# Transformer block with gated recurrent attention and grouped top-two expert routing

A Trainium2 kernel in Tile, and a series of changes to it. Each change is traced through the code, then its result is given.

The kernel takes 1024 tokens of width 1024 in eight tiles of 128 rows. Per-head attention results and sigmoid gates go to `num_d` and `sig_d` in DRAM; `mixed` multiplies them, `project` applies the output projection with the residual, and `logits`, `select` and `first_tokens` route tokens to sixteen experts. fp32 operands are split into a hi and a lo F32R tile, and the main products accumulate hi·hi, hi·lo and lo·hi in PSUM. In the projection loop `project`, `logits`, `first_tokens` and the transposes of `mixed` run as Python generators advanced a few steps at a time, and `tc.manual_schedule` keeps the PE instructions in code order. The other engines are ordered by the scheduler from tile accesses, and a tile waits for a free slot of its tag in its pool.

## The inputs

The reference program's inputs, by name, type and shape:

~~~text
x: float32 [1, 1024, 1024]
p: float32 [1, 1, 1024, 256]
ln1_g: float32 [1, 1024]
ln1_b: float32 [1, 1024]
ln2_g: float32 [1, 1024]
ln2_b: float32 [1, 1024]
mlstm_w_in: float32 [1, 1024, 3080]
mlstm_conv: float32 [1, 4, 1024]
mlstm_gate_b: float32 [1, 8]
mlstm_norm_g: float32 [1, 1024]
mlstm_w_out: float32 [1, 1024, 1024]
gla_w_in: float32 [0, 1024, 3088]
gla_w_a2: float32 [0, 16, 512]
gla_b_a: float32 [0, 512]
gla_norm_g: float32 [0, 1024]
gla_w_out: float32 [0, 1024, 1024]
hgrn_w_in: float32 [0, 1024, 4096]
hgrn_lb: float32 [1, 1024]
hgrn_norm_g: float32 [0, 1024]
hgrn_w_out: float32 [0, 1024, 1024]
router_w: float32 [1024, 16]
router_b: float32 [16]
exp_w_gate: float32 [1, 16, 1024, 512]
exp_w_up: float32 [1, 16, 1024, 512]
exp_w_down: float32 [1, 16, 512, 1024]
ple_w_proj: float32 [1, 256, 1024]
ple_w_gate: float32 [1, 1024, 1024]
~~~

## The kernel

This version passes the check below. Parts that the changes do not touch are left out, as marked.

~~~python
import math
from contextlib import ExitStack
from functools import partial
import numpy as np
import concourse.bacc as bacc
import concourse.bass as bass
import concourse.tile as tile
from concourse import mybir
from concourse.bass_utils import run_bass_kernel_spmd
F32 = mybir.dt.float32
F32R = mybir.dt.float32r
BF = mybir.dt.bfloat16
I32 = mybir.dt.int32
AF = mybir.ActivationFunctionType
ALU = mybir.AluOpType
AX = mybir.AxisListType
PSUM = bass.MemoryType.PSUM
DRAM = bass.MemoryType.DRAM
T = 1024
D = 1024
NT = T // 128
ND = D // 128
H = 4
DK = 128
DV = 256
NE = 16
DE = 512
NF = DE // 128
PLE = 256
EPS = 1e-5
ALPHA = 2.0 ** 0.25
KSCALE = DK ** -0.5
BIG = 1.0e38
NMINI = 8
OVER = 128 * NE + 64 * NMINI
NOVER = 16
ORDER = [r for p in zip(range(NMINI), range(NMINI, NE)) for r in p] + list(range(NE - NMINI, NMINI))
POOL_SHARE = 4
POOL_PHASE = 0
EARLY = 6
RATE = 2
THM = 5
MAN = lambda E: {E.Activation, E.DVE, E.Pool}
PRE = 300
YS = 1
PRZ = 200
EG = 'GG'
EU = 'VG'
NPP = 0
PR = 300
PR1 = 200
ZB = 4
IAT = 1
TH = 1
TV = 1
ADG = 1
ZG = (1, 2, 3, 4, 5, 6, 7)
HS, HV, HG = 1024, 1024, 1024
NB = dict(xg=2, xt=2, ht=2, yo=2, e=2)
def trunk(ctx, tc, io, out):
    nc = tc.nc
    V, S, G, PE, SP = nc.vector, nc.scalar, nc.gpsimd, nc.tensor, nc.sync
    def pool(name, bufs=1, **kw):
        return tc.tile_pool(name=name, bufs=bufs, **kw)
    def f32(ap):
        return ap.bitcast(F32)
    CONV = [None]
    MM = []
    def split(hi, lo, src, eng=None):
        n = src.shape[-1]
        part = lambda a, i, w: a[..., i:i + w] if w < n else a
        eng = eng or V
        wh = HS if n == 2048 else n
        wl = (HV if eng is V else HG) if n == 2048 else n
        for i in range(0, n, wh):
            CONV[0] = S.activation(part(hi, i, wh), part(src, i, wh), AF.Copy)
        for i in range(0, n, wl):
            ins = eng.tensor_tensor(part(lo, i, wl), part(src, i, wl), part(f32(hi), i, wl), op=ALU.subtract)
        return ins
    def product(ps, terms, start=True, stop=True):
        n = len(terms)
        for i, (a, b) in enumerate(terms):
            ins = PE.matmul(ps, a, b, start=start and i == 0, stop=stop and i == n - 1)
        MM.append(ins.ins)
    const = ctx.enter_context(pool("const"))
    dram = ctx.enter_context(tc.tile_pool(name="dram", bufs=1, space=DRAM))
    num_d = dram.tile([NT, 128, H, DV], F32, name="num_d")
    sig_d = dram.tile([NT, 128, H, DV], F32, name="sig_d")
    row_d = dram.tile([2, H, T], F32, name="row_d")
    x1_d = dram.tile([T, D], F32, name="x1_d")
    y_d = dram.tile([OVER + 128 * NOVER, D], F32, name="y_d")
    cm = const.tile([128, 3, 128], F32, name="cm")
    ident, tri, mpos = cm[:, 0], cm[:, 1], cm[:, 2]
    identr = const.tile([128, 128], F32R, name="identr")
    onec = const.tile([128, 4], F32, name="onec")
    epsc = const.tile([128, 1], F32, name="epsc")
    epsa = const.tile([128, 1], F32, name="epsa")
    SPC = const.tile([128, H, NT, 4], F32, name="spc")
    den, ssq, hs, flo = (SPC[:, :, :, i] for i in range(4))
    rt = const
    slot = rt.tile([128, 2, NT], I32, name="slot")
    wtk = rt.tile([128, 2, NT], F32, name="wtk")
    val = rt.tile([128, NE, NT], F32, name="val")
    slf = rt.tile([128, 2, NT], F32, name="slf")
    rid = rt.tile([128, NE], I32, name="rid")
    trips = rt.tile([128, 1], I32, name="trips")
    obase = rt.tile([128, NE], F32, name="obase")
    oend = rt.tile([128, NE], F32, name="oend")
    c16 = rt.tile([128, 3, NE], F32, name="c16")
    io16, io16r, keyb = c16[:, 0], c16[:, 1], c16[:, 2]
    val0 = rt.tile([128, NT], F32, name="val0")
    slots1 = rt.tile([128, 192], BF, name="slots1")
    tokid = rt.tile([128, NT, 2], BF, name="tokid")
    pcol = rt.tile([128, 1], F32, name="pcol")
    trb = rt.tile([128, 2, 128], BF, name="trb")
    rb = rt.tile([128, NE], F32, name="rb")
    LG = rt.tile([128, NT, NE], F32, name="LG")
    cur = rt.tile([128, 2], F32, name="cur")
    skip = rt.tile([128, 1], F32, name="skip")
    SC = rt.tile([128, NT, NE], F32, name="SC")
    OH = rt.tile([128, 2, NT, NE], F32, name="OH")
    AB = rt.tile([128, NE, NT], BF, name="AB")
    RS = rt.tile([128, NE, NT], BF, name="RS")
    def routing_constants(p):
        s192 = p.tile([128, 1056], F32, name="s192", tag="wr", bufs=3)[:, :192]
        tk0 = p.tile([128, 1056], F32, name="tk0", tag="wr", bufs=3)[:, :2 * NT].rearrange("p (c i) -> p c i", c=NT)
# ... lines 127 to 139 left out
    with ExitStack() as pa:
        xpool = pa.enter_context(pool("xT"))
        wpool = pa.enter_context(pool("wA"))
        pmm = pa.enter_context(pool("pmm", bufs=3, space=PSUM))
        pr = ExitStack()
        rp = pr.enter_context(pool("rec", bufs=2, side="right"))
# ... lines 146 to 148 left out
        sel = rp.tile([128, NT, 128], F32, name="sel", tag="wb", bufs=2)[:H, :H]
        taps = rp.tile([128, 2 * H, 4], F32, name="taps", bufs=1)
        gbias = rp.tile([128, 2 * H], F32, name="gbias", bufs=1)
        XH = [xpool.tile([128, ND, 512], F32R, name=f"xh{i}") for i in range(2)]
        XL = [xpool.tile([128, ND, 512], F32R, name=f"xl{i}") for i in range(2)]
        def load_x(half, k2):
            raw = rp.tile([128, T], F32, name="xr", tag="qk", bufs=4)
            SP.dma_start(raw, io["xt"][half, k2])
            for k in (2 * k2, 2 * k2 + 1):
                split(XH[half][:, k], XL[half][:, k], raw[:, 512 * (k % 2):512 * (k % 2) + 512])
        def load_w(src, n):
            raw = wpool.tile([128, 1056], F32, name="wr", tag="wr", bufs=3)[:, :n]
            SP.dma_start(raw, src)
            hi = wpool.tile([128, 1056], F32R, name="wh", tag="wh", bufs=4)[:, :n]
            lo = wpool.tile([128, 1056], F32R, name="wl", tag="wl", bufs=4)[:, :n]
            split(hi, lo, raw)
            return hi, lo
        QK = {}
        def qk_units(*us, first=False):
            w, z = {}, {}
            for u in us:
                w[u] = [p.rearrange("p (k c) -> p k c", k=ND) for p in load_w(io["wqk"][u], ND * 128)]
                z[u] = rp.tile([128, T + 3], F32, name="z")
                G.memset(z[u][:, 0:3], 0.0)
            for half in range(2):
                ps = {u: pmm.tile([128, 512], F32, name="mm") for u in us}
                for k in range(ND):
                    if first and k % 2 == 0:
                        load_x(half, k // 2)
                    for u in us:
                        wh, wl = w[u]
                        product(ps[u], [(wh[:, k], XH[half][:, k]), (wh[:, k], XL[half][:, k]),
                                        (wl[:, k], XH[half][:, k])], k == 0, k == ND - 1)
                for u in us:
                    S.activation(z[u][:, 3 + 512 * half:515 + 512 * half], ps[u], AF.Copy)
            for u in us:
                a = rp.tile([128, T], F32, name="qk", tag="qk", bufs=4)
# ... lines 186 to 191 left out
        def vo_weights(src, n):
            w = [load_w(src[:, 4 * i:4 * i + 4], 4 * n) for i in range(2)]
            return [[t.rearrange("p (k c) -> p k c", k=4) for t in p] for p in w]
        def vo_product(ps, w, t):
            half, o = divmod(t, 4)
            for k in range(ND):
                wh, wl = w[k // 4]
                xh = XH[half][:, k, 128 * o:128 * o + 128]
                xl = XL[half][:, k, 128 * o:128 * o + 128]
                product(ps, [(xh, wh[:, k % 4]), (xh, wl[:, k % 4]), (xl, wh[:, k % 4])],
                        k == 0, k == ND - 1)
        VH, VL = {}, {}
        zg = rp.tile([128, NT, 2 * H], F32, name="zg", bufs=1)
        def v_unit(h):
            n = 264 if h == 0 else 256
            w = vo_weights(io["wv0"] if h == 0 else io["wv"][h - 1], n)
            for t in range(NT):
                ps = pmm.tile([128, 512], F32, name="mm")
                vo_product(ps[:, :n], w, t)
                vh = rp.tile([128, 258], F32R, name="vh", bufs=9)
                vl = rp.tile([128, 258], F32R, name="vl", bufs=9)
# ... lines 213 to 218 left out
        def o_weights(h):
            return vo_weights(io["wo"][h], 256)
        def o_unit(h, w):
            for t in range(NT):
                ps = pmm.tile([128, 512], F32, name="mm")
                vo_product(ps[:, :256], w, t)
                sg = wpool.tile([128, 256], F32, name="sg", bufs=2)
                S.activation(sg, ps[:, :256], AF.Sigmoid)
                SP.dma_start(sig_d[t, :, h], sg)
        g4 = lambda name: rp.tile([128, NT, H], F32, name=name, bufs=1)
        li, lf, nlf, acol, bcol, wks = (g4(n) for n in ("li", "lf", "nlf", "acol", "bcol", "wks"))
        bc = rp.tile([128, H, 3, NT], F32, name="bc", bufs=1)
        decay = rp.tile([128, H, NT], F32, name="decay", bufs=1)
        def gates():
# ... lines 233 to 242 left out
            M = rp.tile([128, NT, 128], F32, name="M", tag="wt", bufs=2)[:H]
            mm = rp.tile([H, 3, NT], F32, name="mrow", bufs=1)
            mx = rp.tile([H, NT + 1], F32, name="mst", bufs=1)
            V.memset(mx[:, 0:1], 0.0)
            pt = psm.tile([128, 128], F32, name="sm")
# ... lines 248 to 250 left out
            br = [pmm.tile([128, 512], F32, name="mm") for _ in range(2)]
# ... lines 252 to 255 left out
            for c in range(NT):
                brow = rp.tile([H, 128], F32, name="brow")
# ... lines 258 to 260 left out
            V.tensor_copy(mm[:, 0], mx[:, :NT])
            V.tensor_copy(mm[:, 2], M[:, :, 127])
            SP.dma_start(row_d[0], M.rearrange("h c j -> h (c j)"))
            wi = rp.tile([128, NT, 128], F32, name="wi", tag="wt", bufs=2)[:H]
            V.tensor_tensor(wi, mm[:, 0, :, None].to_broadcast([H, NT, 128]), M, op=ALU.subtract)
            S.activation(wi, wi, AF.Exp)
            SP.dma_start(row_d[1], wi.rearrange("h c j -> h (c j)"))
            pb = psm.tile([128, 128], F32, name="sm")
            for h in range(H):
                PE.matmul(pb[:, 24 * h:24 * h + 24], sel[:, h], mm.rearrange("h a c -> h (a c)"),
                          start=True, stop=True)
            V.tensor_copy(bc.rearrange("p h a c -> p (h a c)"), pb[:, :24 * H])
            pa_ = psm.tile([128, 128], F32, name="sm")
# ... lines 274 to 276 left out
            pm = psm.tile([128, 128], F32, name="sm")
# ... lines 278 to 287 left out
        def rec(h):
            mb = rp.tile([128, NT, 128], F32, name="mb", bufs=1)
            SP.dma_start(mb.rearrange("p c j -> p (c j)"), row_d[0, h][None, :].to_broadcast([128, T]))
            wb = rp.tile([128, NT, 128], F32, name="wb", tag="wb", bufs=2)
            SP.dma_start(wb.rearrange("p c j -> p (c j)"), row_d[1, h][None, :].to_broadcast([128, T]))
            wt = rp.tile([128, NT, 128], F32, name="wt", tag="wt", bufs=2)
# ... lines 294 to 298 left out
            C = CH = CL = None
            small = lambda name: rp.tile([128, 128], F32R, name=name)
            for c in range(NT):
# ... lines 302 to 305 left out
                st = psm.tile([128, 128], F32, name="sm")
                product(st, [(kh, qh), (kh, ql), (kl, qh)])
                P = rp.tile([128, 128], F32, name="P")
# ... lines 309 to 312 left out
                nu = pnu.tile([128, 258], F32, name="nu")
                if c:
                    qs = rp.tile([128, 128], F32, name="qs")
# ... lines 316 to 320 left out
                nb = rp.tile([128, 256], F32, name="nb", bufs=3)
                S.activation(nb, nu[:, :256], AF.Copy)
                SP.dma_start(num_d[c, :, h], nb)
                sq = rp.tile([128, 256], F32, name="sq", bufs=1)
# ... lines 325 to 328 left out
                kn = psm.tile([128, 128], F32, name="sm")
                PE.transpose(kn, kk[:, cs], ident)
                uh, ul = small("uh"), small("ul")
                sc = wks[:, c, h:h + 1]
                S.activation(uh, kn, AF.Copy, scale=sc)
                V.scalar_tensor_tensor(ul, kn, sc, f32(uh), op0=ALU.mult, op1=ALU.subtract)
                U = puu.tile([128, 258], F32, name="U")
                product(U, [(uh, vh), (uh, vl), (ul, vh)])
                Cn = rp.tile([128, 258], F32, name="C")
# ... lines 338 to 341 left out
                C = Cn
                CH = rp.tile([128, 258], F32R, name="CH")
                CL = rp.tile([128, 258], F32R, name="CL")
# ... lines 345 to 359 left out
        for h in range(H):
            rec(h)
            if h == 1:
                zt = rp.tile([128, T], F32, name="zt", tag="mb", bufs=1)
# ... lines 364 to 375 left out
        wo = pw.enter_context(pool("wout", side="right", reuse_waits="tile"))
        yp = pw.enter_context(pool("yp", side="right", reuse_waits="tile"))
        ptr = ctx.enter_context(pool("ptr2", bufs=3, space=PSUM, side="right", reuse_waits="tile"))
        pix = ctx.enter_context(pool("pix2", bufs=1, space=PSUM, side="right", reuse_waits="tile"))
        routing_constants(wpool)
        ng = wo.tile([128, ND], F32, name="ng")
        S.dma_start(ng, io["ng"])
        rr = wo.tile([128, ND, NE], F32, name="rr")
        lncol = wo.tile([128, 2, ND], F32, name="lncol")
        S.dma_start(rr, io["rw"])
        S.dma_start(lncol, io["lncol"])
        tmp = wo.tile([128, H, NT], F32, name="tmp")
        rd = wo.tile([128, H, NT], F32, name="rd")
# ... lines 389 to 396 left out
        WH, WL = [], []
        def load_wout(k):
            raw = wpool.tile([128, 1056], F32, name="wr", tag="wr", bufs=3)[:, :D]
            SP.dma_start(raw, io["wout"][:, k])
            wh = wo.tile([128, D], F32R, name=f"woh{k}")
            wl = wo.tile([128, D], F32R, name=f"wol{k}")
            S.activation(wh, raw, AF.Copy, scale=ng[:, k:k + 1])
            V.scalar_tensor_tensor(wl, raw, ng[:, k:k + 1], f32(wh), op0=ALU.mult, op1=ALU.subtract)
            WH.append(wh)
            WL.append(wl)
# ... lines 407 to 411 left out
        def transposed(p, hi, lo, tagbase):
            res = [p.tile([128, ND, 128], F32R, name=f"{tagbase}{i}") for i in range(2)]
            def steps():
                for half in range(2):
                    for i, src in enumerate((hi, lo)):
                        pt = ptr.tile([128, 4, 128], F32R, name="tr")
                        for k in range(4):
                            kk = 4 * half + k
                            PE.transpose(pt[:, k], src[:, 128 * kk:128 * kk + 128], identr)
                        dst = res[i][:, 4 * half:4 * half + 4]
                        if i == 0:
                            S.activation(dst, f32(pt), AF.Copy)
                        else:
                            V.tensor_copy(dst, f32(pt))
                        yield
            return res, steps()
        def mixed(t, p):
            nm = yp.tile([128, H, DV], F32, name="nm")
            sg = yp.tile([128, H, DV], F32, name="sgm")
            SP.dma_start(nm, num_d[t])
            SP.dma_start(sg, sig_d[t])
            for h in range(H):
                V.scalar_tensor_tensor(nm[:, h], nm[:, h], hs[:, h, t:t + 1], sg[:, h],
                                       op0=ALU.mult, op1=ALU.mult)
            yh = yp.tile([128, D], F32R, name="yh")
            yl = yp.tile([128, D], F32R, name="yl")
            split(yh, yl, nm.rearrange("p h e -> p (h e)"), G)
            return transposed(p, yh, yl, "yt")
        o_unit(3, w3)
        yt, chain = mixed(0, yp)
        for _ in chain:
            pass
    W3 = (io["eg"], io["eu"], io["ed"])
    rawp = ctx.enter_context(pool("wraw", bufs=4, reuse_waits="tile"))
    def new_raw():
        return rawp.tile([128, 2048], F32, name="wraw")
    pmm = ctx.enter_context(pool("pmm2", bufs=4, space=PSUM, reuse_waits="tile"))
    HOME = {}
    def mt(shape, dt, name, tag=None, **kw):
        return HOME[tag or name].tile(shape, dt, name=name, tag=tag or name, **{"bufs": 2, **kw})
    def home(p, names):
        HOME.update({n: p for n in names.split()})
    pieces = [0]
    PIECES = {}
    def new_piece(kind):
        p = PIECES[kind]
        p.append(p.pop(0))
        lo = p[-1].tile([128, 2048], F32R, name="wlo")
        return p[-1].tile([128, 2048], F32R, name="whi"), lo
    def split_piece(raw, shape, into, eng=None):
        hi, lo = new_piece(into) if isinstance(into, int) else into
        pieces[0] += 1
        split(hi, lo, raw, eng or (G if pieces[0] % 4 == 0 else V))
        a, b = shape
        return (hi.rearrange("p (a b) -> p a b", a=a), lo.rearrange("p (a b) -> p a b", a=a))
    QUEUE, clock = [], [0]
    def queue_piece(raw, shape, kind):
# ... lines 469 to 472 left out
        def chunk(c):
            S.activation(hi[:, c], raw[:, c], AF.Copy)
            eng.tensor_tensor(lo[:, c], raw[:, c], f32(hi)[:, c], op=ALU.subtract)
            left[0] -= 1
# ... lines 477 to 480 left out
    def use(piece):
        while len(piece) > 2 and piece[2][0]:
            QUEUE.pop(0)()
        return piece[:2]
    def tick():
        clock[0] += 1
        if QUEUE and clock[0] % RATE == 0:
            QUEUE.pop(0)()
    def load_part(fetch, m, eng=None):
        res = []
        for half in range(2):
            shape = (4, 512) if m < 2 else (2, D)
            if fetch is None:
                res.append(split_piece(RAW[m, half], shape, m, eng and eng[half]))
            else:
                raw = new_raw()
                fetch(raw, m, half)
                res.append(queue_piece(raw, shape, m))
        return res
    def find_tokens(e, parts, nt=NT, p=None, pi=None):
        pi = pi or pix.tile([128, 512], F32, name="pi")
# ... lines 502 to 504 left out
        for j, (a, b) in enumerate(parts):
            for c in range(nt):
                PE.matmul(pi[:b - a, 2 * j:2 * j + 2], e[:, c, a:b], tokid[:, c], start=c == 0, stop=c == nt - 1)
        for j, (a, b) in enumerate(parts):
            V.tensor_copy(idf[:b - a, j], pi[:b - a, 2 * j:2 * j + 2])
            V.tensor_tensor(idx[j][:b - a], idf[:b - a, j, 0:1], idf[:b - a, j, 1:2], op=ALU.add)
        return idx
    def gather_x(idx, n, rows=T):
        xg = mt([128, D], F32, name="xg")
        GATH[0] = G.indirect_dma_start(out=xg[:n], out_offset=None, in_=x1_d[:rows],
                                       in_offset=bass.IndirectOffsetOnAxis(ap=idx[:n, :1], axis=0))
        return xg, n
    def cut(xg, n):
        xh = mt([128, D], F32R, name="xh", bufs=1)
        xl = mt([128, D], F32R, name="xl", bufs=1)
        LAST[0] = split(xh[:n], xl[:n], xg[:n])
        return xh, xl
    def tr_full(res, hi, lo, nk, name):
        both = nk == NF and mt([128, 2, nk, 128], F32R, name=name)
        for i, src in enumerate((hi, lo)):
            dst = both[:, i] if both else mt([128, nk, 128], F32R, name=f"{name}{i}")
            res.append(dst)
            for q in range(nk // 4):
                pt = ptr.tile([128, 4, 128], F32R, name="tr")
                for k in range(4):
                    kk = 4 * q + k
                    PE.transpose(pt[:, k], src[:, 128 * kk:128 * kk + 128], identr)
                with tc.high_priority(offset=200):
                    if i == 0:
                        CONV[0] = S.activation(dst[:, 4 * q:4 * q + 4], f32(pt), AF.Copy)
                    else:
                        LAST[0] = V.tensor_copy(dst[:, 4 * q:4 * q + 4], f32(pt))
                yield
    def tr_mini(res, hi, lo, nk, name):
        dst = mt([128, nk, 128], F32R, name=name, bufs=1)
        res.append(dst)
        for q in range(nk // 4):
            pt = ptr.tile([128, 4, 128], F32R, name="tr")
            for k in range(4):
                kk = 4 * q + k
                for i, src in enumerate((hi, lo)):
                    PE.transpose(pt[:, k, 64 * i:64 * i + 64], src[:64, 128 * kk:128 * kk + 128],
                                 identr[:64, :64])
            with tc.high_priority(offset=200):
                (S.activation(dst[:, 4 * q:4 * q + 4], f32(pt), AF.Copy) if q % 2 == 0 else
                 V.tensor_copy(dst[:, 4 * q:4 * q + 4], f32(pt)))
            yield
    def first_full(res, x, w):
        ps = pmm.tile([128, 512], F32, name="mm")
        res.append(ps)
        xh, xl = x
        for k in range(ND):
            wh, wl = use(w[k // 4])
            product(ps, [(xh[:, k], wh[:, k % 4]), (xh[:, k], wl[:, k % 4]),
                         (xl[:, k], wh[:, k % 4])], k == 0, k == ND - 1)
            yield
    def first_mini(res, x, w, name):
        ps = pmm.tile([128, 512], F32, name="mm")
        for k in range(ND):
            wh, wl = use(w[k // 4])
            product(ps, [(x[0][:, k], wh[:, k % 4]), (x[0][:, k], wl[:, k % 4])], k == 0, k == ND - 1)
            if k == ND - 1:
                dst = mt([64, DE], F32, name=name, bufs=1)
                fold(ps, dst)
                res.append(dst)
            yield
    def part(f, *a):
        res = []
        return res, f(res, *a)
    def run(chain, n=NT * NE, also=None, first=0, every=1):
        for i, _ in zip(range(n), chain):
            tick()
            if also and i >= first and (i - first) % every == 0:
                next(also, None)
        if also:
            for _ in also:
                pass
    def now(chain):
        for _ in chain:
            pass
    def fold(ps, dst):
        t = mt([64, 512], F32, name="fold", bufs=1)
        S.activation(t, ps[64:], AF.Copy)
        V.tensor_tensor(dst, ps[:64], t, op=ALU.add)
    def silu(g, n):
        sg = mt([128, DE], F32, name="sg", bufs=1)
        S.activation(sg[:n], g[:n], AF.Silu)
        return sg
    def gated(sg, u, n):
        V.tensor_tensor(sg[:n], sg[:n], u[:n], op=ALU.mult)
        return sg
    def halves(sg, n):
        hb = mt([128, 2, DE], F32R, name="hh", bufs=1)
        hh, hl = hb[:, 0], hb[:, 1]
        split(hh[:n], hl[:n], sg[:n])
        return hh, hl
    def full_out(h, w, dst):
        hh, hl = h
        yo = mt([128, D], F32, name="yo")
        for n in range(2):
            ps = pmm.tile([128, 512], F32, name="mm")
            ns = slice(512 * n, 512 * n + 512)
            for k in range(NF):
# ... lines 608 to 610 left out
                if k == NF - 1:
                    S.activation(yo[:, ns], ps, AF.Copy)
                    if n:
                        dst(yo)
                yield
    def mini_out(h, w, dst):
        yo = mt([128, D], F32, name="yo")
        for n in range(2):
            ps = pmm.tile([128, 512], F32, name="mm")
            ns = slice(512 * n, 512 * n + 512)
            for k in range(NF):
# ... lines 622 to 624 left out
                if k == NF - 1:
                    fold(ps, yo[:64, ns])
                    if n:
                        dst(yo)
                yield
    LAST, GATH = [None], [None]
    FETCH, IDX, X, XM, WG, WU, WD, EM = ({} for _ in range(8))
    mini = lambda i: ORDER[i] < NMINI
    def fetcher(r):
        if r == 0:
            FETCH[0] = lambda raw, m, half: SP.dma_start(raw, W3[m][0, half])
            return
        ev = SP.value_load(rid[0:1, ORDER[r]:ORDER[r] + 1], min_val=0, max_val=NE - 1)
        def fetch(raw, m, half):
            SP.dma_start(raw, W3[m][bass.ds(ev, 1), half].rearrange("o p f -> (o p) f"))
        FETCH[r] = fetch
    def mark(r):
        width = 192 if mini(r) else 128
        v = val[:, ORDER[r]]
        e = mt([128, NT, 192], BF, name="e")
        for c in range(NT):
            V.tensor_scalar(e[:, c, :width], slots1[:, :width], v[:, c:c + 1], None, op0=ALU.is_equal)
        EM[r] = e
    def locate(r):
        idx = find_tokens(EM[r], [(0, 128), (128, 192)] if mini(r) else [(0, 128)])
        X[r] = gather_x(idx[0], 128)
        if mini(r):
            XM[r] = gather_x(idx[1], 64)
    def cut_rows(r):
        X[r] = cut(*X[r])
    def cut_mini(r):
        XM[r] = cut(*XM[r])
    def turn(r):
        parts, X[r] = X[r], []
        return tr_full(X[r], *parts, ND, "xt")
    def turn_mini(r):
        parts, XM[r] = XM[r], []
        return tr_mini(XM[r], *parts, ND, "xm")
    def extra_piece(src, kind):
        raw = new_raw()
        SP.dma_start(raw, src)
        return queue_piece(raw, (2, D), kind)
    def embed(ts):
        for t in ts:
# ... lines 669 to 671 left out
            for n in range(2):
                ns = slice(512 * n, 512 * n + 512)
                ps = pmm.tile([128, 512], F32, name="mm")
                for k in range(2):
                    ts = slice(128 * t, 128 * t + 128)
                    product(ps, [(pxt[0][:, k, ts], pwt[0][:, k, ns]), (pxt[0][:, k, ts], pwt[1][:, k, ns]),
                                 (pxt[1][:, k, ts], pwt[0][:, k, ns])], k == 0, k == 1)
                S.activation(PP[t][:, ns], ps, AF.Copy)
    PP = []
    pm_, pe_ = ExitStack(), ExitStack()
    with ExitStack() as pb_:
        sp = pb_.enter_context(pool("outs", reuse_waits="tile"))
        op = pb_.enter_context(pool("outp", bufs=2, reuse_waits="tile"))
        RW = sp.tile([128, ND, 2, NE], F32R, name="RW", bufs=1)
        RZ = sp.tile([128, ND, 2, NE], F32R, name="RZ", bufs=1)
        st2 = sp.tile([32, NE], F32, name="st2", bufs=1)
        S.dma_start(st2, io["st2"])
        gr = sp.tile([128, 2, ND, NE], F32, name="gr", bufs=1)
        ones = sp.tile([128, 128], F32, name="ones", bufs=1)
        cs = sp.tile([128, 2, NE], F32, name="cs", bufs=1)
# ... lines 692 to 696 left out
        V.memset(f32(RZ[:, :, 1]), 0.0)
        V.tensor_reduce(cs, gr.rearrange("p a k e -> p a e k"), axis=AX.X, op=ALU.add)
        pc = pix.tile([128, 512], F32, name="pi")
        PE.matmul(pc[:, :2 * NE], ones, cs.rearrange("p a e -> p (a e)"), start=True, stop=True)
        V.tensor_copy(cs.rearrange("p a e -> p (a e)"), pc[:, :2 * NE])
        MV = {}
        def project(t, yt):
            yth, ytl = yt
            z = op.tile([128, D], F32, name="zres")
            xr = op.tile([128, D], F32, name="xres")
            SP.dma_start(xr, io["x"][128 * t:128 * t + 128])
            bs = sp.tile([128, 2, 6], F32, name="bs", bufs=2)
            xh = op.tile([128, D], F32R, name="xh2")
            xl = op.tile([128, D], F32R, name="xl2")
            ZX[t] = z, (xh, xl)
            for n in range(2):
                ns = slice(512 * n, 512 * n + 512)
                ps = pmm.tile([128, 512], F32, name="mm")
                for k in range(ND):
                    product(ps, [(yth[:, k], WH[k][:, ns]), (yth[:, k], WL[k][:, ns]),
                                 (ytl[:, k], WH[k][:, ns])], k == 0, k == ND - 1)
                    if k == ND - 1:
                        with tc.high_priority(offset=PRZ):
                            V.scalar_tensor_tensor(z[:, ns], xr[:, ns], ALPHA, ps, op0=ALU.mult, op1=ALU.add)
                            split(xh[:, ns], xl[:, ns], z[:, ns], V if n or t == NT - 1 else G)
                            V.bn_stats(bs[:, n], z[:, ns])
                    yield
            mv = sp.tile([128, 4], F32, name="mv", bufs=3)
            V.bn_aggr(mv[:, 0:2], bs)
            S.activation(mv[:, 2:3], mv[:, 1:2], AF.Sqrt, bias=epsc)
            V.reciprocal(mv[:, 2:3], mv[:, 2:3])
            V.scalar_tensor_tensor(mv[:, 3:4], mv[:, 0:1], -1.0, mv[:, 2:3], op0=ALU.mult, op1=ALU.mult)
            shift = sp.tile([128, NE], F32, name="shift", bufs=3)
            V.scalar_tensor_tensor(shift, cs[:, 0], mv[:, 3:4], cs[:, 1], op0=ALU.mult, op1=ALU.add)
            MV[t] = mv, shift
        def store1(t, z):
            mv = MV[t][0]
            if t == NT - 1:
                S.activation(z, z, AF.Identity, bias=mv[:, 3:4], scale=mv[:, 2:3])
                G.tensor_tensor(z, z, g1, op=ALU.mult)
                G.tensor_tensor(z, z, b1, op=ALU.add)
            else:
                V.scalar_tensor_tensor(z, z, mv[:, 0:1], g1, op0=ALU.subtract, op1=ALU.mult)
                V.scalar_tensor_tensor(z, z, mv[:, 2:3], b1, op0=ALU.mult, op1=ALU.add)
            return SP.dma_start(x1_d[128 * t:128 * t + 128], z)
        def logits(t):
            xt, turn = transposed(op, *ZX[t][1], "xt")
            yield from turn
            pl = pix.tile([128, 512], F32, name="pi")
            for k in range(ND):
                product(pl[:32, :128], [(RW[:, k].rearrange("p a e -> p (a e)"), xt[0][:, k]),
                                        (RZ[:, k].rearrange("p a e -> p (a e)"), xt[1][:, k])],
                        k == 0, k == ND - 1)
            with tc.high_priority(offset=PRZ):
                lt = sp.tile([32, 128], F32, name="lt", bufs=2)
                V.tensor_copy(lt, pl[:32, :128])
            yield
            PE.matmul(pl[:, 256:256 + NE], lt, st2, start=True, stop=True)
            mv, shift = MV[t]
            with tc.high_priority(offset=PRZ):
                V.scalar_tensor_tensor(LG[:, t], pl[:, 256:256 + NE], mv[:, 2:3], shift, op0=ALU.mult, op1=ALU.add)
            yield
        def select(c0, c1):
            n = c1 - c0
            tt = V.tensor_tensor
            tmp_ = lambda *sh: sp.tile([128, *sh], F32, name=f"sel{len(tmps)}_{n}", bufs=1 if n > 1 else 2)
            tmps = []
            def new(*sh):
                t = tmp_(*sh)
                tmps.append(t)
                return t
            over = lambda a, k: a[:, :, None].to_broadcast([128, n, k])
            flat = lambda a: a.rearrange("p c g -> p (c g)")
            lg, sc = LG[:, c0:c1], SC[:, c0:c1]
            bm, sm, sl = new(n), new(n), new(n, NE)
            V.tensor_reduce(bm, lg, axis=AX.X, op=ALU.max)
            tt(sc, lg, over(bm, NE), op=ALU.subtract)
            S.activation(sc, sc, AF.Exp)
            V.tensor_reduce(sm, sc, axis=AX.X, op=ALU.add)
            V.reciprocal(sm, sm)
            rbb = rb[:, None, :].to_broadcast([128, n, NE])
            if n == 1:
                V.scalar_tensor_tensor(sl, sc, sm, rbb, op0=ALU.mult, op1=ALU.add)
                V.tensor_scalar(sc, sc, sm, None, op0=ALU.mult)
            else:
                tt(sc, sc, over(sm, NE), op=ALU.mult)
                tt(sl, sc, rbb, op=ALU.add)
            s4 = sl.rearrange("p c (g i) -> p (c g) i", i=4)
            gmx, gmn = new(n * 4, 2), new(n * 4, 2)
            tt(gmx, s4[:, :, 0:4:2], s4[:, :, 1:4:2], op=ALU.max)
            tt(gmn, s4[:, :, 0:4:2], s4[:, :, 1:4:2], op=ALU.min)
            t1, t2, t3 = new(n, 4), new(n, 4), new(n, 4)
            tt(flat(t1), gmx[:, :, 0], gmx[:, :, 1], op=ALU.min)
            tt(flat(t2), gmn[:, :, 0], gmn[:, :, 1], op=ALU.max)
            tt(flat(t3), gmx[:, :, 0], gmx[:, :, 1], op=ALU.max)
            tt(t1, t1, t2, op=ALU.max)
            tt(t1, t3, t1, op=ALU.add)
            def first_max(o, a, k, inv=False):
                V.tensor_reduce(bm, a, axis=AX.X, op=ALU.max)
                r = io16r[:, None, :k].to_broadcast([128, n, k])
                if n == 1:
                    V.scalar_tensor_tensor(o, a, bm, r, op0=ALU.is_equal, op1=ALU.mult)
                else:
                    tt(o, a, over(bm, k), op=ALU.is_equal)
                    tt(o, o, r, op=ALU.mult)
                V.tensor_reduce(bm, o, axis=AX.X, op=ALU.max)
                if n == 1:
                    V.tensor_scalar(o, o, bm, -BIG if inv else None, op0=ALU.is_lt if inv else ALU.is_equal,
                                    **(dict(op1=ALU.mult) if inv else {}))
                else:
                    tt(o, o, over(bm, k), op=ALU.is_lt if inv else ALU.is_equal)
                    if inv:
                        V.tensor_scalar(o, o, -BIG, None, op0=ALU.mult)
            first_max(t2, t1, 4, True)
            tt(s4, s4, flat(t2)[:, :, None].to_broadcast([128, n * 4, 4]), op=ALU.add)
            first_max(OH[:, 0, c0:c1], sl, NE)
            V.scalar_tensor_tensor(sl, OH[:, 0, c0:c1], -3.0 * BIG, sl, op0=ALU.mult, op1=ALU.add)
            first_max(OH[:, 1, c0:c1], sl, NE)
            tt(AB[:, :, c0:c1].rearrange("p e c -> p c e"), OH[:, 0, c0:c1], OH[:, 1, c0:c1], op=ALU.add)
        def first_tokens():
            ab = AB[:, 0, :EARLY]
            inc = sp.tile([128, EARLY], BF, name="inc")
            e = yp.tile([128, EARLY, 128], BF, name="e0", tag="sgm")
            p = pmm.tile([128, 512], F32, name="mm")
            V.tensor_tensor_scan(inc, RS[:, 0, :EARLY], ab, 0.0, op0=ALU.mult, op1=ALU.add)
            PE.matmul(p[:, :EARLY], trb[:, 0], ab, start=True, stop=False)
            PE.matmul(p[:, :EARLY], trb[:, 1], inc, start=False, stop=True)
            PE.matmul(p[:, 8:9], trb[:, 1], inc[:, EARLY - 1:EARLY], start=True, stop=True)
            v = val0[:, :EARLY]
            V.scalar_tensor_tensor(v, p[:, :EARLY], 128.0, ab, op0=ALU.is_lt, op1=ALU.mult)
            V.scalar_tensor_tensor(v, p[:, :EARLY], 1.0, v, op0=ALU.add, op1=ALU.mult)
            for c in range(EARLY):
                V.tensor_scalar(e[:, c], slots1[:, :128], v[:, c:c + 1], None, op0=ALU.is_equal)
            V.tensor_scalar(skip, p[:, 8:9], 128.0, 128.0, op0=ALU.min, op1=ALU.subtract)
            yield
            idx = find_tokens(e, [(0, 128)], EARLY, sp, p[:, 16:32])[0]
            xg = op.tile([128, D], F32, name="xg0", tag="xres")
            GATH[0] = G.indirect_dma_start(out=xg, out_offset=None, in_=x1_d[:128 * EARLY],
                                           in_offset=bass.IndirectOffsetOnAxis(ap=idx, axis=0))
            xh = op.tile([128, D], F32R, name="xh0", tag="xh2")
            xl = op.tile([128, D], F32R, name="xl0", tag="xl2")
            split(xh, xl, xg)
            X[0] = xh, xl
            yield
        ZX, RAW = {}, {}
        manual = ExitStack()
        manual.enter_context(tc.manual_schedule(engines={mybir.EngineType.PE}))
        lchain = fchain = None
        for t in range(NT):
            chain = project(t, yt)
            run(chain, 2)
            if t == EARLY + 1:
                run(chain, 1)
                fchain = first_tokens()
                with tc.high_priority(offset=PRE):
                    next(fchain)
            if t:
                lchain = logits(t - 1)
                run(lchain, 2)
                run(chain, 2)
                run(lchain, 2)
                run(chain, 3)
                run(lchain, 1)
                if fchain:
                    with tc.high_priority(offset=PRE):
                        next(fchain)
                run(chain, 2)
                run(lchain, 1)
                with tc.high_priority(offset=PRE):
                    if t == EARLY - 1:
                        select(0, t)
                    elif t >= EARLY:
                        select(t - 1, t)
                store1(t - 1, ZX[t - 1][0])
            if t == 0:
                g1 = op.tile([128, D], F32, name="g1", bufs=1)
                b1 = op.tile([128, D], F32, name="b1", bufs=1)
                S.dma_start(g1, io["ln1_g"].to_broadcast([128, D]))
                S.dma_start(b1, io["ln1_b"].to_broadcast([128, D]))
            if t + 1 < NT:
                yt, ychain = mixed(t + 1, op)
                run(chain, NT * NE, ychain, YS)
            if t == 4:
                for m in range(2):
                    for half in range(2):
                        RAW[m, half] = new_raw()
                        SP.dma_start(RAW[m, half], W3[m][0, half])
            run(chain)
        pw.close()
# ... lines 886 to 890 left out
        fetcher(0)
        lchain = logits(NT - 1)
        now(turn(0))
        WG[0] = load_part(None, 0, eng=[dict(V=V, G=G)[c] for c in EG])
        now(lchain)
        select(NT - 1, NT)
        store1(NT - 1, ZX[NT - 1][0])
    with pe_:
        wp = [pe_.enter_context(pool(f"moew{i}", reuse_waits="tile")) for i in range(2, 6)]
        PIECES[1], PIECES[2] = wp[:2], wp[2:]
        home(pm_.enter_context(pool("moem", reuse_waits="tile")), "xm hm gs us fold e")
        last = NE - 1
        first_slot = lambda i: 128 * ORDER[i] + 64 * min(ORDER[i], NMINI)
        space = [mt([128, D], F32, name="space", tag=f"xt{i}") for i in range(2)]
# ... lines 905 to 921 left out
        def fetch(r, m):
            return load_part(FETCH[r], m)
        def out_full(r, h):
            b0 = first_slot(r)
            return full_out(h, WD[r], lambda yo: SP.dma_start(y_d[b0:b0 + 128], yo))
        def out_mini(r, h):
            b0 = first_slot(r) + 128
            return mini_out(h, WD[r], lambda yo: SP.dma_start(y_d[b0:b0 + 64], yo[:64]))
# ... lines 930 to 932 left out
        WD[0] = fetch(0, 2)
        incl = mt([128, 2 * D], BF, name="incl", tag="xg")[:, :NE * NT].rearrange("p (e c) -> p e c", e=NE)
        V.tensor_tensor_scan(flat(incl), flat(RS), flat(AB), 0.0, op0=ALU.mult, op1=ALU.add)
        pp = pmm.tile([128, 512], F32, name="mm")
# ... lines 937 to 945 left out
        V.tensor_copy(flat(prefs), prefp)
        V.tensor_scalar(prefs[:, 0, EARLY:], prefs[:, 0, EARLY:], skip, None, op0=ALU.subtract)
        V.scalar_tensor_tensor(val0, prefs[:, 0], 192.0, AB[:, 0], op0=ALU.is_lt, op1=ALU.mult)
        V.scalar_tensor_tensor(val0, prefs[:, 0], 1.0, val0, op0=ALU.add, op1=ALU.mult)
        with tc.high_priority(offset=PRE):
            eb = mt([128, NT, 64], BF, name="eb", tag="ht")
            for c in range(NT):
                V.tensor_scalar(eb[:, c], slots1[:, 128:192], val0[:, c:c + 1], None, op0=ALU.is_equal)
# ... lines 954 to 1019 left out
        E = mybir.EngineType
# ... lines 1021 to 1142 left out
        with tc.If(n_over > 0), tc.For_i(0, n_over):
# ... lines 1144 to 1156 left out
            W = {}
            def fetch(m):
                for half in range(2):
                    G.indirect_dma_start(out=own[half][1], out_offset=None,
                                         in_=W3[m].rearrange("e i p f -> (e i p) f"),
                                         in_offset=bass.IndirectOffsetOnAxis(ap=wi[:, half:half + 1], axis=0))
            def parts(m):
                for half in range(2):
                    W[half] = split_piece(own[half][1], (4, 512) if m < 2 else (2, D), own[half][0], V)
# ... lines 1166 to 1204 left out
        AD = G if ADG else V
        def sums2(t):
            ts = slice(128 * t, 128 * t + 128)
            y = [op.tile([128, D], F32, name=f"y{k}") for k in range(2)]
# ... lines 1209 to 1236 left out
        def turn2(xh, xl):
            res = []
            for i, src in enumerate((xh, xl)):
                dst = mt([128, ND, 128], F32R, name=f"x2t{i}", tag=f"xt{i}")
                for q in range(2):
                    pt = ptr.tile([128, 4, 128], F32R, name="tr")
# ... lines 1243 to 1251 left out
        AD = G if ADG else V
# ... lines 1253 to 1255 left out
        Z = {}
# ... lines 1257 to 1259 left out
        WE = WU[NE] + [split_piece(raws[i], (2, D), 2, (V, G)[i]) for i in range(2)]
# ... lines 1261 to 1266 left out
        for t in range(NT):
# ... lines 1268 to 1274 left out
            PS = []
            for n in range(2):
                ns = slice(512 * n, 512 * n + 512)
                ps = pmm.tile([128, 512], F32, name="mm")
# ... lines 1279 to 1338 left out
def _build(nc, shapes):
    io = {n: nc.dram_tensor(n, s, F32, kind="ExternalInput").ap() for n, s in shapes.items()}
    out = nc.dram_tensor("out", (T, D), F32, kind="ExternalOutput").ap()
    with tile.TileContext(nc, schedule_with_timeline_sim=True) as tc, ExitStack() as ctx:
        trunk(ctx, tc, io, out)
def kernel(**inputs):
    arrays = _layout(**inputs)
    nc = bacc.Bacc("TRN2", target_bir_lowering=False, num_devices=1)
    _build(nc, {n: a.shape for n, a in arrays.items()})
    r = run_bass_kernel_spmd(nc, [arrays], core_ids=[0])
    return r.results[0]["out"].reshape(1, T, D)
~~~

## The check

Each version is built for the chip and then run in the instruction-level simulator with its race detector on. The run must end, and the outputs must be finite and agree with the reference within bounds. A version can fail by a data race (a PSUM bank conflict among them), a semaphore race, a deadlock, NaN or inf, wrong values, a read of memory that it has not written, or a refusal by the build. The simulator fills memory that was never written with NaN and refuses most reads of bytes that still belong to an earlier tile. Tile gives a tile its slot at its first write; tiles of one tag take their slots in the order in which the code first writes them, while other ready work may be reordered; a deadlock over slots is found when the kernel is built.

## Change 1, to the kernel above

~~~diff
--- before.py
+++ after.py
@@ -43,6 +43,8 @@
 MAN = lambda E: {E.Activation, E.DVE, E.Pool}
 PRE = 300
 YS = 1
+F1 = 1
+PRS = 1000
 PRZ = 200
 EG = 'GG'
 EU = 'VG'
@@ -841,32 +843,34 @@
         ZX, RAW = {}, {}
         manual = ExitStack()
         manual.enter_context(tc.manual_schedule(engines={mybir.EngineType.PE}))
-        lchain = fchain = None
         for t in range(NT):
             chain = project(t, yt)
             run(chain, 2)
-            if t == EARLY + 1:
-                run(chain, 1)
-                fchain = first_tokens()
-                with tc.high_priority(offset=PRE):
-                    next(fchain)
+            fchain = None
             if t:
                 lchain = logits(t - 1)
                 run(lchain, 2)
                 run(chain, 2)
                 run(lchain, 2)
-                run(chain, 3)
+                if t == EARLY + 1:
+                    run(chain, F1)
+                    fchain = first_tokens()
+                    with tc.high_priority(offset=PRE):
+                        next(fchain)
+                    run(chain, 3 - F1)
+                else:
+                    run(chain, 3)
                 run(lchain, 1)
+                run(chain, 2)
+                run(lchain, 1)
+                with tc.high_priority(offset=PRS):
+                    if t == 4:
+                        select(0, t)
+                    elif t > 4:
+                        select(t - 1, t)
                 if fchain:
                     with tc.high_priority(offset=PRE):
                         next(fchain)
-                run(chain, 2)
-                run(lchain, 1)
-                with tc.high_priority(offset=PRE):
-                    if t == EARLY - 1:
-                        select(0, t)
-                    elif t >= EARLY:
-                        select(t - 1, t)
                 store1(t - 1, ZX[t - 1][0])
             if t == 0:
                 g1 = op.tile([128, D], F32, name="g1", bufs=1)
~~~

The change moves both steps of `first_tokens` later in the loop, starts the grouped `select` at `t == 4`, and gives `select` its own priority offset `PRS`. Two things are to be checked: whether the `select` calls write every column of `AB[:, 0, :EARLY]` before `first_tokens` reads it, and whether the new PE order lets the `mm`, `xres`, `xh2` and `xl2` slots free up without a cycle.

`logits` yields six times: four in `transposed`, one after `lt`, one after `LG[:, t]`. The loop advances it 2 + 2 + 1 + 1 steps before `select`. At `t == 4`, `LG` columns 0 to 3 exist for `select(0, t)`; `t` = 5 and 6 add columns 4 and 5. `first_tokens` starts at `t == EARLY + 1`, which is 7, and reads `AB[:, 0, :EARLY]`, columns 0 to 5. All six come from earlier iterations, and `PRS` moves priority, not the tracked dependence.

At `t` = 7, `project` has taken 2 + 2 + `F1` = 5 steps before the first `next(fchain)` and 9 before the second. The open `mm` tiles are `ps` for `n` = 0, `p`, and `ps` for `n` = 1: three of four slots. `xg0` takes the `xres` slot of `project(6)`, whose reads belong to iteration 6. `xh0` and `xl0` follow `project(7)`'s tiles, first written at step 8, and take `project(6)`'s slots, last read by the four transpose steps of `logits(6)`. Those precede `first_tokens` on PE, so no cycle forms.

Verdict: it passes the check.

Result: the version passed the check.

## Change 2, on top of change 1

~~~diff
--- before.py
+++ after.py
@@ -420,11 +420,7 @@
                         for k in range(4):
                             kk = 4 * half + k
                             PE.transpose(pt[:, k], src[:, 128 * kk:128 * kk + 128], identr)
-                        dst = res[i][:, 4 * half:4 * half + 4]
-                        if i == 0:
-                            S.activation(dst, f32(pt), AF.Copy)
-                        else:
-                            V.tensor_copy(dst, f32(pt))
+                        S.activation(res[i][:, 4 * half:4 * half + 4], f32(pt), AF.Copy)
                         yield
             return res, steps()
         def mixed(t, p):
~~~

The change has `transposed` copy both halves out of `pt` with `S.activation`, so that VectorE no longer takes the lo half. Two things are to be checked: whether the ScalarE queue can drain the three `ptr` buffers in an order that the manual PE schedule with the moved `first_tokens` allows, and whether `yt1` and `xt1` receive the lo values unaltered by the other engine.

At `t` = 7 the two `run(lchain, 2)` calls fill the four `pt` tiles of `logits(6)`, and `first_tokens` begins after them. It draws `p` from `pmm2`, so it takes none of the three `ptr` slots. The fourth `pt` waits for the copy of the first, which needs earlier transposes and the `xt0` slot that `logits(4)` last read. The ScalarE work of `first_tokens` is the hi copy in `split(xh, xl, xg)`. It needs the gather, and so the `find_tokens` matmuls, which follow all of `logits(6)` on PE. Only ready work is reordered on ScalarE, so that copy cannot be queued ahead of one that PE needs before those matmuls.

`yl` and `xl2` are F32R tiles, and `pt` carries their transposes in F32R. The Trainium skill's pages on ScalarE and VectorE give both engines fp32 internal computation, and this copy has no scale or bias. A number already stored as F32R is written to F32R again. Two halves of four blocks cover all `ND` = 8 blocks of `yt1` and `xt1`, with the lo values unaltered.

Verdict: it passes the check.

Result: the version passed the check.

## Change 3, to the kernel above

~~~diff
--- before.py
+++ after.py
@@ -860,13 +860,6 @@
                 if fchain:
                     with tc.high_priority(offset=PRE):
                         next(fchain)
-                run(chain, 2)
-                run(lchain, 1)
-                with tc.high_priority(offset=PRE):
-                    if t == EARLY - 1:
-                        select(0, t)
-                    elif t >= EARLY:
-                        select(t - 1, t)
                 store1(t - 1, ZX[t - 1][0])
             if t == 0:
                 g1 = op.tile([128, D], F32, name="g1", bufs=1)
~~~

The change deletes, from the loop's `if t:` branch, the last `run(chain, 2)`, the last `run(lchain, 1)` and the calls to `select`. Two things are to be checked: whether each `logits(t - 1)` generator still reaches its write of `LG[:, t - 1]`, and whether every column of `AB`, `OH` and `SC` is written before `first_tokens` and the later routing code read it.

`logits` yields six times: four in `transposed`, one after the copy into `lt`, and one after the write of `LG[:, t]`. The calls that remain advance it 2 + 2 + 1 = 5 steps, and the next iteration replaces `lchain`. So `logits(t - 1)` stops before its last write for `t` = 1 to 7, and `LG` columns 0 to 6 stay unwritten. That fault is not the one met: in the printed code only `select` reads `LG`, and the one call left, `select(NT - 1, NT)`, uses column 7, which `now(lchain)` completes.

`select` is also the only printed writer of `AB`. At `t == EARLY + 1`, which is 7, `next(fchain)` enters `first_tokens`, where `ab = AB[:, 0, :EARLY]` names columns 0 to 5. `V.tensor_tensor_scan(inc, RS[:, 0, :EARLY], ab` and the matmul with `trb[:, 0], ab` both read it, and no earlier write exists for either to wait on. The remaining `select` comes after the loop and fills column 7 alone. The first use of `AB` therefore reads six columns that were never written.

Verdict: it reads memory that it has not written, or goes out of bounds.

Result: the version read memory that it had not written, or went out of bounds.

~~~text
RuntimeError: Attempt to read data for sbuf tensor AB_91 (id: 32) accessed memory that's uninitialized
~~~

## Change 4, on top of change 2

~~~diff
--- before.py
+++ after.py
@@ -813,8 +813,8 @@
             tt(AB[:, :, c0:c1].rearrange("p e c -> p c e"), OH[:, 0, c0:c1], OH[:, 1, c0:c1], op=ALU.add)
         def first_tokens():
             ab = AB[:, 0, :EARLY]
-            inc = sp.tile([128, EARLY], BF, name="inc")
-            e = yp.tile([128, EARLY, 128], BF, name="e0", tag="sgm")
+            inc = yp.tile([128, EARLY], BF, name="inc", tag="sgm")
+            e = yp.tile([128, EARLY, 128], BF, name="e0", tag="nm")
             p = pmm.tile([128, 512], F32, name="mm")
             V.tensor_tensor_scan(inc, RS[:, 0, :EARLY], ab, 0.0, op0=ALU.mult, op1=ALU.add)
             PE.matmul(p[:, :EARLY], trb[:, 0], ab, start=True, stop=False)
~~~

The change places `inc` of `first_tokens` in `yp` under tag `sgm` and moves `e` from tag `sgm` to tag `nm`. Two things are to be checked: whether the last `nm` and `sgm` tiles of `mixed` have had all their reads before `e` and `inc` take those slots, and whether `inc` and `e` keep their slots until the matmuls of `first_tokens` and `find_tokens` have read them.

`yp` keeps the default `bufs=1`, and `mixed` always takes `nm` and `sgm` from it. The last call is `mixed(t + 1, op)` at `t` = 6. In it four `V.scalar_tensor_tensor` calls read `sg`, and `split` reads `nm` once on ScalarE and once on GpSimd. At `t` = 7 `inc` takes the `sgm` slot after the four multiplies, and `e` takes the `nm` slot after the two `split` reads. Those reads depend on the loads from `num_d` and `sig_d` and on the `yh` and `yl` slots, last read by transposes run at `t` = 5. Nothing among them needs iteration 7. The sizes fit: 1536 and 12 bytes in slots of 4096.

`inc` is read by two matmuls with `trb[:, 1]`, and `e` by the six matmuls that `find_tokens` issues for `nt` = 6. A tile is released only after all its accessors. So each tile keeps its slot through its final matmul; no later `mixed` asks for either tag, and both `next(fchain)` calls are traced before `pw.close()`.

Verdict: it passes the check.

Result: the version passed the check.
